# A change to a kernel

A Trainium2 kernel in raw Bass. Each change is traced through the code before it is run; then its result is given, and at the end why.

## The inputs

From the reference program:

~~~python
D_MODEL = 2048
BATCH = 1
SEQ = 256
DEPTH = 1
HEAD_DIM = 64
N_MIXERS = 4
HEADS_PER_MIXER = 8
GROUP_WIDTH = HEADS_PER_MIXER * HEAD_DIM
MIX_WIDTH = N_MIXERS * GROUP_WIDTH
N_HEADS_TOTAL = N_MIXERS * HEADS_PER_MIXER
SCALE = HEAD_DIM ** -0.5
REL_BUCKETS = 32
REL_MAX_DIST = 2048
DILATED_CONFIGS = ((128, 1), (512, 4), (2048, 16))
SWA_WINDOW = 128
SWA_KV_HEADS = 2
MOBA_BLOCK = 256
MOBA_TOPK = 3
NSA_KV_HEADS = 2
NSA_CMP_BLOCK = 32
NSA_CMP_STRIDE = 16
NSA_CMP_HIDDEN = 128
NSA_SLC_BLOCK = 64
NSA_SLC_TOPN = 16
NSA_WINDOW = 512
BAND_BLOCK = 128
QUERY_CHUNK = 64
N_EXPERTS = 16
N_EXPERT_GROUPS = 4
TOPK_GROUPS = 1
TOPK_EXPERTS = 2
D_EXPERT = 512
NORM_EPS = 1e-6
NEG_INF = -1e30
KV_B = SWA_KV_HEADS * HEAD_DIM
KV_D = NSA_KV_HEADS * HEAD_DIM
IN_COLS = sum(IN_SIZES)
D_HYENA = D_MODEL // 2
HYENA_GROUPS = 8
HYENA_ORDER = 2
HYENA_SHORT = 3
FILTER_EMB = 33
FILTER_ORDER = 64
FAST_DECAY = 0.3
SLOW_DECAY = 1.5
DECAY_TARGET = 1e-2
MOD_SHIFT = 0.0
N_DIR = 2
def setup_inputs(seed=0):
    out = dict(first_inputs(seed))
    for name, value in second_inputs(seed + 1).items():
        if name != "x":
            out[name + "_2"] = value
    return out
def setup_inputs(seed=0):
    import zlib
    import numpy as np
    out = dict(_drawn_inputs(seed))
    spreads = {}
    factors = {'norm1_g': 5.647, 'nsa_pe_k': 2.715, 'sinks': 8.0, 'mix_norm_g': 7.234, 'norm2_g': 4.425}
    for name, (base, spread) in spreads.items():
        noise = np.random.default_rng([zlib.crc32(name.encode()), seed]).standard_normal(out[name].shape)
        drawn = base * np.exp(spread * noise) if base else spread * noise
        out[name] = __import__('jax').numpy.asarray(drawn.astype(out[name].dtype))
    for name, factor in factors.items():
        out[name] = (out[name] * factor).astype(out[name].dtype)
    return out
~~~

## The kernel

This version passes the check below. Parts that the changes do not touch are left out, as marked.

~~~python
import math
from contextlib import ExitStack
import numpy as np
import concourse.bass as bass
from concourse import mybir
F32 = mybir.dt.float32
F32R = mybir.dt.float32r
ACT = mybir.ActivationFunctionType
ALU = mybir.AluOpType
AX = mybir.AxisListType.X
P = 128
T = 256
TH = T // P
D = 2048
DC = D // P
# ... lines 16 to 18 left out
HALF = UNIT // 2
ARENA = 14400
SLOTS = 4
SCALE = HD ** -0.5
EPS = 1e-6
NEG = -1e30
TINY = float(np.finfo(np.float32).tiny)
N_EXP = 16
# ... lines 27 to 32 left out
ADA_UNITS = 5 * DC
# ... lines 34 to 51 left out
PHASES = [
    ("a_q", 4), ("a_k", 4), ("a_v", 4), ("c_q", 4), ("c_k", 4), ("c_v", 4), ("b_q", 4), ("small", 8),
    ("d_q", 4), ("mix_part", 12), ("mix_out", 4), ("moe", 12 * N_EXP), ("hyena", 24), ("sgu_u", 8), ("sgu_v", 8),
    ("gate_hy", 16), ("branch_hy", 8), ("gate_sgu", 16), ("branch_sgu", 8), ("out2", 16),
    ("ffn_in0", 32), ("ffn_down0", 16), ("ffn_in1", 32), ("ffn_down1", 16), ("ffn_in2", 24), ("ffn_down2", 12),
# ... lines 57 to 70 stand in the diff
FFN_BLOCKS = (4, 4, 3)
# ... lines 72 to 98 left out
def shape_tables():
# ... lines 100 to 136 left out
    lo, hi = math.log(1e-2) / 1.5, math.log(1e-2) / 0.3
# ... lines 138 to 141 left out
    order = np.zeros((P, 384), f)
    order[:, 0:256] = np.arange(256)[None, :]
    order[:, 256:384] = np.arange(P)[:, None] < np.arange(P)[None, :]
    return dict(order=order, tab=tab, onehot=onehot, owner=owner, dft_k=dft_k, dft_z=dft_z, zt=zt, decay=decay)
class Chain:
    def __init__(self, engine, sem):
        self.engine, self.sem, self.n, self.off = engine, sem, 0, 0
# ... lines 149 to 157 left out
def two_blocks(nc, d, out):
    with ExitStack() as ctx:
# ... lines 160 to 168 left out
        h_hi, h_lo = h_two[:, 0, :, :], h_two[:, 1, :, :]
# ... lines 170 to 177 left out
        ones = sb("ones", [P, P])
        mod = sb("mod", [P, 6 * DC])
        gain = sb("gain", [P, DC])
        stat = sb("stat", [P, 160])
# ... lines 182 to 184 left out
        route = sb("route", [P, 8], mybir.dt.int32)
        def at(off, *shape, parts=P):
            assert off + int(np.prod(shape)) <= ARENA
            v = arena[0:parts, off:off + int(np.prod(shape))]
            if len(shape) == 2:
                v = v.rearrange("p (a b) -> p a b", a=shape[0])
            if len(shape) == 3:
                v = v.rearrange("p (a b c) -> p a b c", a=shape[0], b=shape[1])
            return v
        ident = tab[:, TAB_ID:TAB_ID + P]
# ... lines 195 to 199 left out
        ps = ctx.enter_context(nc.psum_tensor("ps", [P, 8, 512], F32))
# ... lines 201 to 203 left out
        def sem(name):
            if name not in sems:
                sems[name] = ctx.enter_context(nc.semaphore(name))
            return sems[name]
        landed = [sem(f"landed{s}") for s in range(SLOTS)]
        ada_done, hi_ready, lo_ready, half_done = sem("ada_done"), sem("hi_ready"), sem("lo_ready"), sem("half_done")
        mod_ready = sem("mod_ready")
# ... lines 211 to 249 left out
        xhat, hf = at(0, TH, D), at(4096, DC, T)
# ... lines 251 to 257 left out
        g_tok, hid_tok = at(10496, TH, 512), at(11520, TH, 512)
        ro = 12000
        comb_sorted, comb_slot = at(12752, TH, N_EXP), at(12784, 4, 8)
# ... lines 261 to 266 stand in the diff
        hs_hi, hs_lo = (r[:, 8:16, :].rearrange("p a (b n) -> p (a b) n", n=P) for r in (r_hi, r_lo))
# ... lines 268 to 291 left out
        def run_groups(engine, phase, body, per_iter=1, before=None, after=None, unrolled=False):
# ... lines 293 to 315 left out
        def _(sp):
# ... lines 317 to 375 left out
            for t in range(16):
                for k in share(t):
                    part_weight(k)
                if t < FOURTH_HALVES - GAP_ASIDES:
# ... lines 380 to 388 stand in the diff
                    quarter = sp_units[bass.ds(first, 8)].rearrange("(j w) p n -> w p j n", w=2)[u // 4][:, :, u % 4 * 512:u % 4 * 512 + 512]
                    sp.dma_start(raw[:, n % SLOTS, :].rearrange("p (j n) -> p j n", j=4), quarter).then_inc(landed[n % SLOTS], 16)
                else:
                    sp.dma_start(raw[:, n % SLOTS, :], sp_units[bass.ds(first + u, 1)].rearrange("a p n -> (a p) n"))\
                        .then_inc(landed[n % SLOTS], 16)
            stream(group_base("hyena"), group_base("ffn_in0"))
            for part in range(3):
                for n in range(SIZE[f"ffn_in{part}"]):
# ... lines 397 to 399 left out
                    sp.wait_ge(lo_ready, 2 * unit - 6)
                    sp.dma_start(raw[:, n % SLOTS, :].rearrange("p (j n) -> p j n", j=4), quarter).then_inc(landed[n % SLOTS], 16)
                stream(group_base(f"ffn_down{part}"), group_base(f"ffn_down{part}") + SIZE[f"ffn_down{part}"] // SLOTS)
            for n in range(2 * TH):
                h, cut = n // 2, slice(n % 2 * HALF, (n % 2 + 1) * HALF)
                sp.wait_ge(sem("y_ready"), n + 1)
                sp.dma_start(out[0, h * P:(h + 1) * P, cut], x[:, h, cut]).then_inc(sem("y_stored"), 16)
            sp.wait_ge(sem("y_stored"), 32 * TH)
        @block.gpsimd
        def _(pool):
            def load(name, *pairs):
                for dst, src in pairs:
                    pool.dma_start(dst, src).then_inc(sem(name), 16)
# ... lines 413 to 431 left out
            pool.wait_ge(sem("norm_lo"), norm_count("h1", "lo", 4))
# ... lines 433 to 439 left out
            load("ld_cmp", (w1v, d["w1v"]), (w2c, d["w2kv"]), (peT, d["pe"]))
            pool.wait_ge(sem("att_out"), 16 * 2)
            toeplitz(1, toep2)
            load("ld_cmp", (w1k, d["w1k"]))
# ... lines 444 to 459 stand in the diff
                    pool.wait_ge(sem("spec_ready"), 4 * b)
                else:
                    pool.wait_ge(sem("seq_t"), 9)
                    load("ld_dftz", (at(2560, 2048), d["dft_z"]))
# ... lines 464 to 467 left out
            pool.wait_ge(sem("cols_added"), 2 + 8)
            load("ld_rowf", (row, d["norm_final_g"].partition_broadcast(P)))
        @block.scalar
        def _(act):
            def hi(g, k):
# ... lines 473 to 478 left out
                act.activation(dst, src, ACT.Copy).then_inc(hi_ready, 1)
# ... lines 480 to 483 left out
            def phase(name, step=None, per_iter=1, unrolled=False):
                def body(g, i, final):
                    for k in range(8 * per_iter):
                        if not (final and k + 3 >= 8 * per_iter):
                            hi(g, k + 3)
                        if step:
                            step(g, i, k)
                run_groups(act, name, body, per_iter, unrolled=unrolled)
            def done(g, k):
                act.wait_ge(half_done, 8 * g + (k + 1))
            def copy(dst, src):
                return act.activation(dst, src, ACT.Copy)
# ... lines 496 to 515 left out
            def norm_root(name, ready, width, src, junk, unit=None):
                if name != "h1":
                    act.activation(stat[:, 159:160], ones[:, 0:1], ACT.Sqrt)
                for h in range(1 if name in SHARED else TH):
                    if h == 0:
                        act.wait_ge(sem(ready[0]), ready[1])
                    act.activation(junk[:, h, 0:width], src[:, h, 0:width], ACT.Square,
                                   accum_out=stat[:, h:h + 1]).then_inc(sem("norm_sq"), 1)
                act.wait_ge(sem("norm_ms"), norm_count(name, "ms", 1))
                act.activation(stat[:, 4:6], stat[:, 2:4], ACT.Sqrt).then_inc(sem("norm_rt"), 1)
                if unit is not None:
                    act.wait_ge(sem("norm_rs"), norm_count(name, "rs", 1))
                    act.activation(unit[:, 0, :], src[:, 0, :], ACT.Copy, scale=stat[:, 6:7]).then_inc(sem("norm_xa"), 1)
# ... lines 529 to 532 left out
                    act.wait_ge(sem("norm_f"), norm_count(name, "f", c // 4 + 1))
# ... lines 534 to 580 left out
            def exps(first, n, sink, beside=None, dst=None, partial=False):
                if beside:
                    g, heads = group_base(beside), heads_out(dst, "q_out", lambda s: 6 + s % 2)
                for t in range(n + 1):
                    if partial and t % 6 == 4:
                        part_out(t // 6 + 1)
                    if t < n:
# ... lines 588 to 594 left out
                        for h, (lo, w) in enumerate(((0, 128), (128, 256))):
                            act.activation(prob[:, t % 2, lo:lo + w], ps[:, t % 2, lo:lo + w], ACT.Exp,
                                           scale=SCALE, bias=stat[:, 8 + 2 * (t % 2) + h:9 + 2 * (t % 2) + h],
                                           accum_out=stat[:, 120 + 2 * (t % 4) + h:121 + 2 * (t % 4) + h]).then_inc(sem("att_p"), 1)
# ... lines 599 to 651 left out
            copy(c_fourth, c_row).then_inc(sem("c_moved"), 1)
# ... lines 653 to 659 left out
            for r in range(4):
# ... lines 661 to 663 left out
                copy(cpT[0:N_CMP, :], ps[0:N_CMP, 3, :]).then_inc(sem("cmp_pt"), 1)
# ... lines 665 to 669 left out
            norm_root("mixD", ("att_out", 82), 512, mix, mix_junk)
            act.wait_ge(sem("aside_done"), ASIDE_HALVES)
            for q in range(4):
# ... lines 673 to 688 stand in the diff
                hi(gm, 1)
            norm_hi("hs", h_hi, DC, hf, 0, moe_hi)
            hi(gm, 2)
# ... lines 692 to 704 stand in the diff
                if late_at(kk) == 0:
                    load_mod(late_slot, (kk - LATE_FROM) // 5 + ADA_UNITS)
                if kk == LATE_FROM + 2:
                    act.wait_ge(sem("ld_c"), 16)
                    act.activation(late_c, late_c, ACT.Silu).then_inc(sem("c_ready"), 1)
                if k == 2 and p:
                    hidden_hi(p - 1)
# ... lines 712 to 722 stand in the diff
                    copy(row[:, q * 512:(q + 1) * 512], ps[:, 3, :]).then_inc(sem("row_ready"), 1)
                if k == 18 and p % 4 == 3 and p < 15:
                    s = p // 4
                    act.wait_ge(half_done, 8 * gm + moe_at(p) + 16)
                    copy(hs_hi, h_hi[:, :, bass.ds(P * tile_of[s], P)]).then_inc(sem("hs_hi"), 1)
# ... lines 728 to 736 left out
            for name, sem_name, src, junk, sums in (("x1", "x_moe", x, at(4096, TH, D), stat[:, 0:2]),
                                                    ("h2", "x1_rows", xhat, under_r[:, :, D:2 * D], squares)):
                for h in range(TH):
                    act.wait_ge(sem(sem_name), h + 1)
                    act.activation(junk[:, h, :], src[:, h, :], ACT.Square, accum_out=sums[:, h:h + 1]).then_inc(sem("norm_sq"), 1)
            act.wait_ge(sem("norm_ms"), norm_count("x1", "ms", 1))
            act.activation(stat[:, 84:86], stat[:, 82:84], ACT.Sqrt).then_inc(sem("norm_rt"), 1)
            act.wait_ge(sem("norm_ms"), norm_count("h2", "ms", 1))
            act.activation(stat[:, 4:6], stat[:, 2:4], ACT.Sqrt).then_inc(sem("norm_rt"), 1)
            act.wait_ge(sem("norm_rs"), norm_count("h2", "rs", 1))
            act.activation(xhat[:, 0, :], xhat[:, 0, :], ACT.Copy, scale=stat[:, 6:7]).then_inc(sem("norm_xa"), 1)
# ... lines 748 to 792 left out
            def gate_step(g, i, k):
                n = 8 * i + k
                if n == LN_AT[2]:
                    act.wait_ge(sem("ln_var"), 1)
                    act.activation(stat[:, 4:6], stat[:, 2:4], ACT.Sqrt).then_inc(sem("ln_rt"), 1)
                first_gate(g, i, k)
                if 0 <= n - GATED_AT < 8:
                    h = n - GATED_AT
                    act.wait_ge(sem("ysgu_f"), h + 1)
                    copy(r_hi[:, 8 + h, :], yf[:, h % 2, :]).then_inc(sem("ysgu_hi"), 1)
# ... lines 803 to 807 left out
            def merged_hi(g, i, k):
                act.wait_ge(sem("merged_f"), 8 * i + k + 5)
                copy(h_hi[:, bass.ds(8 * i + k, 1), :], mf[:, k % 2:k % 2 + 1, :]).then_inc(sem("merged_hi"), 1)
            phase("branch_sgu", merged_hi)
# ... lines 812 to 821 stand in the diff
                    if k == 2 and i:
                        ffn_hi(q0 + i - 1, i - 1)
# ... lines 824 to 831 stand in the diff
                phase(f"ffn_in{part}", ffn_step, per_iter=2, unrolled=True)
                phase(f"ffn_down{part}", last_step, per_iter=2 if FFN_BLOCKS[part] == 4 else 3, unrolled=True)
            norm("y", ("cols_added", SHARED["y"]), spread=False)
        @block.vector
        def _(dve):
            ch = Chain(dve, sem("dve_chain"))
            def lo(g, k):
# ... lines 839 to 843 left out
                dve.tensor_tensor(low, src, high, ALU.subtract).then_inc(lo_ready, 1)
            def phase(name, step=None, per_iter=1, links=0, early=None, unrolled=False):
                def body(g, i, final):
                    for k in range(8 * per_iter):
                        if early:
                            early(i, k)
                        if not (final and k + 3 >= 8 * per_iter):
                            lo(g, k + 3)
                        if isinstance(g, int) and 8 * g + k < GAP_AT:
                            aside(8 * g + k)
                        if step:
                            step(g, i, k)
                before = (lambda i: ch.enter(i, links)) if links else None
                run_groups(dve, name, body, per_iter, before, ch.leave if links else None, unrolled)
# ... lines 858 to 866 left out
            def norm_unit(name, width, src, spread, xh):
                if name in SHARED:
                    dve.wait_ge(sem("cols_added"), SHARED[name])
                    ch(dve.tensor_tensor_reduce(xhat[:, 1, :], src[:, 1, :], src[:, 1, :], 1.0, 0.0, ALU.mult, ALU.add, stat[:, 1:2]))
                dve.wait_ge(sem("norm_sq"), norm_count(name, "sq", 1 if name in SHARED else 2))
                dve.tensor_scalar(stat[:, 2:4], stat[:, 0:2], 1.0 / width, EPS, ALU.mult, ALU.add).then_inc(sem("norm_ms"), 1)
                dve.wait_ge(sem("norm_rt"), norm_count(name, "rt", 1))
                if spread and width == D:
                    dve.reciprocal(stat[:, 6:8], stat[:, 4:6]).then_inc(sem("norm_rs"), 1)
                    dve.wait_ge(sem("norm_rs"), norm_count(name, "rs", 1))
                else:
                    ch(dve.reciprocal(stat[:, 6:8], stat[:, 4:6]))
                if not spread:
                    return
                for h in range(1 if width == D else 0, TH):
                    dve.tensor_scalar(xh[:, h, 0:width], src[:, h, 0:width], stat[:, 6 + h:7 + h], None, ALU.mult)\
                        .then_inc(sem("norm_xh"), 1)
            def norm_split(name, dst, tiles, f, first, gain, bias, split=True, early=None, early_at=7):
                def low(c):
                    dve.wait_ge(sem("norm_hi"), norm_count(name, "hi", c // 4 + 1))
                    dve.tensor_tensor(dst[1][:, first + c:first + c + 4, :], f[:, c:c + 4, :],
                                      dst[0][:, first + c:first + c + 4, :].bitcast(F32), ALU.subtract)\
                        .then_inc(sem("norm_lo"), 1)
                for c in range(tiles):
                    if c % 2 == 0:
                        dve.wait_ge(sem("norm_t"), norm_count(name, "t", c // 2 + 1))
                    src_ps = ps[:, TURN_BANKS.get(name, range(4))[c // 2 % 4], (c % 2) * T:(c % 2 + 1) * T]
                    if bias is None:
                        ins = dve.tensor_scalar(f[:, c, :], src_ps, gain[:, c:c + 1], None, ALU.mult)
                    else:
                        ins = dve.tensor_scalar(f[:, c, :], src_ps, gain[:, c:c + 1], bias[:, c:c + 1], ALU.mult, ALU.add)
                    if c % 4 == 3:
                        ins.then_inc(sem("norm_f"), 1)
                        dve.wait_ge(sem("norm_f"), norm_count(name, "f", c // 4 + 1))
                        if split and c >= 7:
                            low(c - 7)
                        if early and c == early_at:
                            early()
                if split:
                    low(tiles - 4)
# ... lines 907 to 1003 left out
            def gated_norm_gain(section, name):
                ch(dve.scalar_tensor_tensor(gain[:, :], mod[:, section * DC:(section + 1) * DC], 1.0, col(name, DC),
                                            ALU.add, ALU.mult))
# ... lines 1007 to 1148 left out
            dve.wait_ge(mod_ready, 3 * DC // 4)
# ... lines 1150 to 1153 left out
            def gate_diag(q):
                if q == 0:
                    dve.wait_ge(mod_ready, ADA_UNITS // 4 + LATE_UNITS)
                else:
                    dve.wait_ge(sem("row_mm"), DC + 4 * q)
                for c in range(4 * q, 4 * q + 4):
                    dve.tensor_scalar(diag[:, c % 4, :], ident, mod[:, 5 * DC + c:5 * DC + c + 1], None, ALU.mult)\
# ... lines 1161 to 1179 stand in the diff
                    if not r or u % per_cb != per_cb - 1:
# ... lines 1181 to 1184 left out
                    for h in range(TH):
# ... lines 1186 to 1188 left out
                        ins = dve.tensor_tensor(o, o, acc_ps, ALU.add)
# ... lines 1190 to 1206 stand in the diff
            tri = tab[:, TAB_TRI:TAB_TRI + 16].rearrange("p (a b) -> p a b", a=4)
# ... lines 1208 to 1231 left out
            dve.wait_ge(sem("ld_router"), 48)
# ... lines 1233 to 1244 left out
            ch(dve.tensor_reduce(where[:, 0:1], where[:, 4:7], AX, ALU.add))
            ch(dve.tensor_scalar(where[:, 4:7], count_up[:, 0:3], where[:, 0:1], None, ALU.is_ge))
# ... lines 1247 to 1252 stand in the diff
                lo(gm, 0)
                lo(gm, 1)
            norm_split("hs", (h_hi, h_lo), DC, hf, 0, gain, mod[:, 3 * DC:4 * DC], early=moe_lo)
            lo(gm, 2)
            dve.wait_ge(sem("routed"), 1)
            group = [dve.value_load(route[0:1, s:s + 1], min_val=0, max_val=3) for s in range(4)]
# ... lines 1259 to 1262 left out
            ch(dve.tensor_copy(comb_slot[:, 0, :].rearrange("p (a e) -> p a e", a=TH), comb_sorted[:, :, bass.ds(4 * group[0], 4)]))
            flat = at(12752, TH * N_EXP)
# ... lines 1265 to 1276 stand in the diff
                dve.wait_ge(half_done, 8 * gm + kk + 1)
# ... lines 1278 to 1289 left out
            def expert_step(p, k, kk):
                if k == 3 and p:
                    hidden_lo(p - 1)
                if late_at(kk) == 4:
                    if kk == LATE_FROM + 4:
                        dve.wait_ge(sem("c_ready"), 2)
# ... lines 1296 to 1310 stand in the diff
                    down_out(p - 1, (k - 16) // 2, kk)
                if k == 18 and p % 4 == 3 and p < 15:
                    dve.wait_ge(half_done, 8 * gm + moe_at(p) + 16)
                    dve.tensor_copy(hs_lo, h_lo[:, :, bass.ds(P * tile_of[p // 4], P)]).then_inc(sem("hs_lo"), 1)
            def add_unsorted(cb):
                cut = slice(512 * cb, 512 * cb + 512)
                if cb == 0:
                    dve.wait_ge(sem("row_ready"), 8)
                for h in range(TH):
                    tmp = at(6144 + 512 * h, 512) if cb == 3 else at(10240, 512)
# ... lines 1321 to 1340 left out
            def scaled(name, row_sem, value, done_sem):
                norm(name, spread=False)
                dve.wait_ge(sem(row_sem), value)
                for n in range(2 * TH):
                    h, cut = n // 2, slice(n % 2 * HALF, (n % 2 + 1) * HALF)
# ... lines 1346 to 1353 left out
            dve.tensor_scalar(mean, stat[:, 0:2], 1.0 / D, EPS, ALU.mult, ALU.add).then_inc(sem("norm_ms"), 1)
            dve.wait_ge(sem("norm_ms"), norm_count("x1", "ms", 1))
            ch(dve.tensor_scalar(mean_eps, mean, EPS, None, ALU.mult))
            dve.wait_ge(sem("norm_sq"), norm_count("h2", "sq", 2))
            dve.scalar_tensor_tensor(stat[:, 2:4], squares, 1.0 / D, mean_eps, ALU.mult, ALU.add).then_inc(sem("norm_ms"), 1)
            dve.wait_ge(sem("norm_rt"), norm_count("h2", "rt", 1))
            dve.reciprocal(stat[:, 6:8], stat[:, 4:6]).then_inc(sem("norm_rs"), 1)
            dve.wait_ge(sem("norm_rs"), norm_count("h2", "rs", 1))
            dve.tensor_scalar(xhat[:, 1, :], xhat[:, 1, :], stat[:, 7:8], None, ALU.mult).then_inc(sem("norm_xh"), 1)
# ... lines 1363 to 1397 left out
            for b in range(4):
                o, q = divmod(b, 2)
                cut = slice(q * 512, (q + 1) * 512)
# ... lines 1401 to 1497 left out
            dve.wait_ge(sem("x1_rows"), 4)
# ... lines 1499 to 1510 stand in the diff
                def ffn_step(g, i, k, q0=q0):
                    if k == 3 and i:
# ... lines 1513 to 1522 stand in the diff
# ... lines 1523 to 1527 left out
        def _(pe):
            def mm(o, a, b, start=True, stop=True):
                return pe.matmul(o, a, b, start=start, stop=stop)
# ... lines 1531 to 1534 left out
            def keep_warm(n, bank):
                for _ in range(n):
                    mm(ps[:, bank, :].rearrange("p (a n) -> p a n", a=4), ident, ones[:, :].unsqueeze(1).broadcast_to([P, 4, P]))
# ... lines 1538 to 1541 left out
            def phase(name, step, per_iter=1, unrolled=False):
                def body(g, i, final):
                    for k in range(8 * per_iter):
                        pe.wait_ge(lo_ready, 8 * g + (k + 1))
                        step(g, i, k).then_inc(half_done, 1)
                run_groups(pe, name, body, per_iter, unrolled=unrolled)
# ... lines 1548 to 1624 left out
            def turn(name, tiles=DC, xh=xhat):
                pe.wait_ge(sem("norm_xh"), norm_count(name, "xh", 1 if tiles == DC else 2))
                if tiles == DC:
                    pe.wait_ge(sem("norm_xa"), norm_count(name, "xa", 1))
                for p in range(tiles // 2):
                    if p >= 4:
                        pe.wait_ge(sem("norm_f"), norm_count(name, "f", (p - 4) // 2 + 1))
                    for c in range(2):
                        for h in range(TH):
                            ins = pe.transpose(ps[:, TURN_BANKS.get(name, range(4))[p % 4], c * T + h * P:c * T + (h + 1) * P],
                                               xh[:, h, (2 * p + c) * P:(2 * p + c + 1) * P], ident)
                    ins.then_inc(sem("norm_t"), 1)
# ... lines 1637 to 1702 left out
            pe.wait_ge(sem("norm_f"), norm_count("mixA", "f", 1))
# ... lines 1704 to 1734 left out
            pe.wait_ge(sem("norm_f"), norm_count("mixC", "f", 1))
# ... lines 1736 to 1775 left out
            pe.wait_ge(sem("norm_f"), norm_count("mixB", "f", 1))
            attend(24, 16, lambda t: (slc if t < 8 else win)[0](t), lambda t: (slc if t < 8 else win)[1](t), qT2, partial=True)
            for c in range(DC):
# ... lines 1779 to 1781 left out
                mm(ps[:, ROW_BANKS[c // 4], (c % 4) * P:(c % 4 + 1) * P], ones[:, :], mix_diag[:, c, :]).then_inc(sem("row_mm"), 1)
            turn("mixD", 4, mix)
            keep_warm(3, 4)
            pe.wait_ge(sem("norm_lo"), norm_count("mixD", "lo", 1))
            def spread_row(q):
                for c in range(4 * q, 4 * q + 4):
                    pe.wait_ge(sem("diag_ready"), DC + c + 1)
                    mm(ps[:, 3, (c % 4) * P:(c % 4 + 1) * P], ones[:, :], diag[:, c % 4, :]).then_inc(sem("row_mm"), 1)
            def column_blocks(name, first, per_cb, src, hidden=None, unrolled=False, ready=None):
                def step(g, i, k):
                    u = k // 2
                    cb, kq = divmod(u, per_cb)
                    if k % 2 == 0 and kq == 0:
                        pe.wait_ge(sem("cols_added"), 2 * i + (first + cb + 1))
                    if ready and i == 0 and cb == 0 and k % 2 == 0:
                        pe.wait_ge(sem(ready), 4 * kq + 4)
                    if hidden is not None and i == 0:
# ... lines 1799 to 1805 stand in the diff
                cb = k // 2
                if k == 2:
# ... lines 1808 to 1824 stand in the diff
            mm(ps[:, 5, 0:4], before, mask[:, 0, :])
            mm(ps[:, 5, 4:8], ones[:, :], mask[:, 0, :], True, False)
            mm(ps[:, 5, 4:8], before, mask[:, 1, :], False, True)
# ... lines 1828 to 1832 left out
            pe.wait_ge(sem("hs_lo"), 2)
            for p in range(DC // 2):
                if p >= 4:
                    pe.wait_ge(sem("norm_f"), norm_count("hs", "f", (p - 4) // 2 + 1))
                for c in range(2):
                    for h in range(TH):
                        o, cut = ps[:, TURN_BANKS["hs"][p % 4], c * T:(c + 1) * T], slice(h * D + (2 * p + c) * P, h * D + (2 * p + c + 1) * P)
# ... lines 1840 to 1846 left out
            for a in range(TH):
                for h in range(TH):
                    ins = pe.transpose(ps[:, 4, (2 * a + h) * P:(2 * a + h + 1) * P], perm[:, h, a * P:(a + 1) * P], ident)
# ... lines 1850 to 1863 stand in the diff
                    c = 4 * (u % 4) + 2 * (k % 2) + j
                    for t in range(tiles):
                        bank = 2 * (u // 4) + t if p < 4 else 2 * (p % 2) + u // 4
                        src = H(c, t * P, (t + 1) * P) if p < 4 else (hs_hi[:, c, :], hs_lo[:, c, :])
                        ins = three(ps[:, bank, :], src, w(kk, j * 512, 512), c == 0, c == DC - 1)
                return ins
# ... lines 1870 to 1876 stand in the diff
                    pe.wait_ge(sem("down_out"), 16 + 4 * (q // 4 - 1))
# ... lines 1878 to 1882 left out
                                    f == 0 and (q < 4 or q % 4 == 0), f == 3 and (q < 4 or q % 4 == 3))
# ... lines 1884 to 1890 stand in the diff
                for k in range(16):
# ... lines 1892 to 1897 left out
                    if p == 0 and k < 8 and k % 2 == 0:
                        pe.wait_ge(sem("norm_lo"), norm_count("hs", "lo", k // 2 + 1))
# ... lines 1900 to 1950 left out
            for b in range(4):
                q = b % 2
                cut = slice(q * 512, (q + 1) * 512)
# ... lines 1954 to 2022 left out
            column_blocks("out2", 4, 4, H, ready="merged_lo")
# ... lines 2024 to 2038 stand in the diff
                    u = k // 2
# ... lines 2040 to 2048 stand in the diff
                phase(f"ffn_in{part}", gate_up, per_iter=2, unrolled=True)
                column_blocks(f"ffn_down{part}", 8 + 4 * part, FFN_BLOCKS[part], R, q0, unrolled=True)
# ... lines 2051 to 2121 left out
~~~

## The check

Each version is built for the chip and then run in the instruction-level simulator with its race detector on. The run must end, and the outputs must be finite and agree with the reference within bounds. A version can fail by a data race, a semaphore race, a deadlock, NaN or inf, wrong values, a read of memory that it has not written, or a refusal by the build. The simulator fills memory that was never written with NaN and refuses most reads of bytes that still belong to an earlier tile.

## Change 1, to the kernel above

~~~diff
--- before.py
+++ after.py
@@ -57,14 +57,14 @@
 ]
 NORMS = [("h1", 16), ("mixA", 4), ("mixC", 4), ("mixB", 4), ("mixD", 4), ("hm", 16), ("hs", 16), ("x1", 0), ("h2", 16), ("hf", 16), ("y", 0)]
 TURN_BANKS = {"h2": (4, 5, 6, 7), "hs": (2, 3, 6, 7), "hf": (4, 5, 6, 7)}
-SHARED = {"hm": 2 + 4, "hf": 2 + 8, "y": 2 + 20}
+SHARED = {"hf": 2 + 8, "y": 2 + 20}
 def norm_count(name, kind, n):
     for other, tiles in NORMS:
         if other == name:
             return n
         made = {"sq": 2 - (other in SHARED), "ms": 1, "rt": 1, "rs": tiles == 16, "xa": tiles == 16,
                 "xh": 2 * (tiles > 0) - (tiles == 16), "t": tiles // 2, "f": tiles // 4, "hi": tiles // 4, "lo": tiles // 4}
-        if (other == "hm" and kind in ("hi", "lo")) or (other == "hs" and kind not in ("t", "f", "hi", "lo")):
+        if (other == "hm" and kind not in ("ms", "rt", "rs")) or (other == "hs" and kind not in ("t", "f", "hi", "lo")):
             continue
         n += made[kind]
 FFN_TILES = (16, 16, 12)
@@ -261,6 +261,8 @@
         start_of, where = at(12816, 4), at(12820, 8)
         place, spot = at(12828, TH, 4), at(12836, TH)
         count_up, before = at(12864, T), at(13120, P)
+        router_wg, router_part, router_sum = at(13248, DC, 16), at(13504, DC, 16), at(13760, 16)
+        router_shift, mixed_sums = at(13776, 16), stat[:, 136:144]
         xs_hi, xs_lo = r_hi.rearrange("p c n -> p (c n)"), r_lo.rearrange("p c n -> p (c n)")
         perm_r = [n_hi.rearrange("p c n -> p (c n)")[:, 0:T], n_lo.rearrange("p c n -> p (c n)")[:, 0:T]]
         perm, perm_t = at(13248, TH, T), at(13760, TH, T)
@@ -380,9 +382,11 @@
                     aside(used + 3)
                     used += 1
             sp.wait_ge(sem("routed"), 1)
-            group = [sp.value_load(route[0:1, s:s + 1], min_val=0, max_val=3) for s in range(4)]
+            group = []
             for n in range(SIZE["moe"]):
                 p, u = moe_unit(n)
+                if p // 4 == len(group):
+                    group.append(sp.value_load(route[0:1, p // 4:p // 4 + 1], min_val=0, max_val=3))
                 sp.wait_ge(lo_ready, 2 * (BASE["moe"] + n) - 6)
                 first = 48 * group[p // 4] + (ADA_UNITS + BASE["moe"] + 12 * (p % 4))
                 if u < 8:
@@ -444,16 +448,16 @@
             pool.wait_ge(sem("cmp_hidden"), 2)
             toeplitz(3, toep)
             pool.wait_ge(sem("aside_done"), ASIDE_HALVES)
+            load("ld_router", (at(ro, DC, 16), d["router_w"]), (at(ro + 256, 16), d["router_bias"].partition_broadcast(P)))
             load("ld_x", (x[:, 1, :], x_rows[:, 1, :]))
             pool.wait_ge(sem("att_out"), 82)
             load("ld_x", (x[:, 0, :], x_rows[:, 0, :]))
             pool.wait_ge(sem("norm_lo"), norm_count("mixD", "lo", 1))
-            load("ld_router", (at(ro, DC, 16), d["router_w"]), (at(ro + 256, 16), d["router_bias"].partition_broadcast(P)),
-                 (at(12864, 384), d["order"]))
+            load("ld_router", (at(12864, 384), d["order"]))
             pool.wait_ge(sem("norm_lo"), norm_count("hs", "lo", 4))
             pool.wait_ge(half_done, 8 * group_base("moe") + 6)
             load("ld_c", (late_c, d["c_row"].partition_broadcast(P)))
-            pool.wait_ge(sem("moe_t"), N_EXP)
+            pool.wait_ge(sem("hidden_t"), N_EXP)
             load("ld_rowg", (row_x1, d["final_g"].partition_broadcast(P)))
             for b in range(4):
                 if b:
@@ -673,16 +677,28 @@
                 act.wait_ge(sem("row_mm"), 4 * q + 4)
                 copy(mix_row[:, 512 * q:512 * q + 512], ps[:, ROW_BANKS[q], :]).then_inc(sem("row_ready"), 1)
             norm_hi("mixD", r_hi, 4, mixf, 12)
-            phase("mix_out")
-            norm_root("hm", ("cols_added", SHARED["hm"]), D, x, xhat, xhat)
+            act.activation(stat[:, 159:160], ones[:, 0:1], ACT.Sqrt)
+            def turned_out(cb):
+                for h in range(TH):
+                    act.wait_ge(sem("mixed_t"), 2 * cb + h + 1)
+                    copy(hf[:, 4 * cb:4 * cb + 4, h * P:(h + 1) * P], ps[:, h, :].rearrange("p (c n) -> p c n", c=4))\
+                        .then_inc(sem("mixed_out"), 1)
+                    act.activation(xhat[:, h, 512 * cb:512 * cb + 512], x[:, h, 512 * cb:512 * cb + 512], ACT.Square,
+                                   accum_out=mixed_sums[:, 4 * h + cb:4 * h + cb + 1]).then_inc(sem("mixed_sq"), 1)
+            def mixed_step(g, i, k):
+                if k in (4, 6):
+                    turned_out(k // 2 - 2)
+            phase("mix_out", mixed_step)
+            for cb in range(2, 4):
+                turned_out(cb)
+            act.wait_ge(sem("norm_ms"), norm_count("hm", "ms", 1))
+            act.activation(stat[:, 4:6], stat[:, 2:4], ACT.Sqrt).then_inc(sem("norm_rt"), 1)
+            act.activation(stat[:, 159:160], ones[:, 0:1], ACT.Sigmoid)
+            act.wait_ge(sem("router_ready"), 2)
+            act.activation(at(ro + 272, TH, 16), at(ro + 304, TH, 16), ACT.Sigmoid).then_inc(sem("affinity"), 1)
+            act.wait_ge(sem("norm_rs"), norm_count("hm", "rs", 1))
             for h in range(TH):
-                if h:
-                    act.wait_ge(sem("norm_xh"), norm_count("hm", "xh", 1))
-                else:
-                    act.wait_ge(sem("norm_xa"), norm_count("hm", "xa", 1))
-                copy(xs_hi[:, h * D:(h + 1) * D], xhat[:, h, :]).then_inc(sem("hs_hi"), 1)
-            act.wait_ge(sem("router_mm"), 1)
-            act.activation(at(ro + 272, TH, 16), ps[:, 6:8, 0:16], ACT.Sigmoid).then_inc(sem("affinity"), 1)
+                act.activation(xs_hi[:, h * D:(h + 1) * D], x[:, h, :], ACT.Copy, scale=stat[:, 6 + h:7 + h]).then_inc(sem("hs_hi"), 1)
             gm = group_base("moe")
             def moe_hi():
                 hi(gm, 0)
@@ -692,13 +708,13 @@
             act.wait_ge(sem("routed"), 1)
             tile_of = [act.value_load(route[0:1, 4 + s:5 + s], min_val=0, max_val=1) for s in range(3)]
             def hidden_hi(q):
-                act.wait_ge(sem("moe_t"), q + 1)
+                act.wait_ge(sem("hidden_t"), q + 1)
                 if q < 4:
                     for t in range(TH):
                         ins = copy(r_hi[:, 0:4, t * P:(t + 1) * P], ps[:, 4 + t, :].rearrange("p (f n) -> p f n", f=4))
                 else:
                     ins = copy(r_hi[:, 0:4, 0:P], ps[:, 2 * (q % 2), :].rearrange("p (f n) -> p f n", f=4))
-                ins.then_inc(sem("moe_hi"), 1)
+                ins.then_inc(sem("hidden_hi"), 1)
             def expert_step(p, k, kk):
                 if kk == 0:
                     act.wait_ge(sem("norm_lo"), norm_count("hs", "lo", 4))
@@ -712,11 +728,11 @@
                 if k == 7:
                     done(gm, kk)
                     if p:
-                        act.wait_ge(sem("moe_pair"), p)
+                        act.wait_ge(sem("hidden_pair"), p)
                     if p < 4:
-                        act.activation(g_tok[:, :, :], ps[:, 0:2, :], ACT.Silu).then_inc(sem("moe_silu"), 1)
+                        act.activation(g_tok[:, :, :], ps[:, 0:2, :], ACT.Silu).then_inc(sem("hidden_silu"), 1)
                     else:
-                        act.activation(g_tok[:, 0, :], ps[:, 2 * (p % 2), :], ACT.Silu).then_inc(sem("moe_silu"), 1)
+                        act.activation(g_tok[:, 0, :], ps[:, 2 * (p % 2), :], ACT.Silu).then_inc(sem("hidden_silu"), 1)
                 if p in ROW_EXPERTS and k == 6:
                     q = ROW_EXPERTS.index(p)
                     act.wait_ge(sem("row_mm"), DC + 4 * q + 4)
@@ -812,10 +828,10 @@
             phase("out2", per_iter=2, unrolled=True)
             norm("hf", ("cols_added", SHARED["hf"]))
             def ffn_hi(q, b):
-                act.wait_ge(sem("ffn_t"), q + 1)
+                act.wait_ge(sem("hidden_t"), N_EXP + q + 1)
                 for h in range(TH):
                     ins = copy(r_hi[:, 4 * b:4 * b + 4, h * P:(h + 1) * P], ps[:, 6 + h, :].rearrange("p (f n) -> p f n", f=4))
-                ins.then_inc(sem("ffn_hi"), 1)
+                ins.then_inc(sem("hidden_hi"), 1)
             for part in range(3):
                 q0 = sum(FFN_BLOCKS[:part])
                 def ffn_step(g, i, k, q0=q0):
@@ -824,8 +840,8 @@
                     if k == 7:
                         done(g, k)
                         if q0 + i:
-                            act.wait_ge(sem("ffn_pair"), q0 + i)
-                        act.activation(g_tok[:, :, :], ps[:, 0:2, :], ACT.Silu).then_inc(sem("ffn_silu"), 1)
+                            act.wait_ge(sem("hidden_pair"), N_EXP + q0 + i)
+                        act.activation(g_tok[:, :, :], ps[:, 0:2, :], ACT.Silu).then_inc(sem("hidden_silu"), 1)
                 def last_step(g, i, k, part=part, q0=q0):
                     if i == 0 and k == 2:
                         ffn_hi(q0 + FFN_BLOCKS[part] - 1, FFN_BLOCKS[part] - 1)
@@ -1161,19 +1177,31 @@
                         .then_inc(sem("diag_ready"), 1)
             dve.wait_ge(sem("row_ready"), 4)
             dve.wait_ge(sem("ld_x"), 48)
+            def router_gain():
+                dve.wait_ge(mod_ready, ADA_UNITS // 4)
+                dve.wait_ge(sem("ld_router"), 32)
+                gated_norm_gain(4, "norm2")
+                w = at(ro, DC, 16)
+                ch(dve.tensor_tensor(router_wg, w, gain[:, :].unsqueeze(2).broadcast_to([P, DC, 16]), ALU.mult))
+                ch(dve.tensor_tensor(router_part, w, mod[:, 3 * DC:4 * DC].unsqueeze(2).broadcast_to([P, DC, 16]), ALU.mult))
+                dve.tensor_reduce(router_sum, router_part.rearrange("p c e -> p e c"), AX, ALU.add).then_inc(sem("router_ready"), 1)
             def add_mixed(g, i, k):
                 if k % 2 == 0:
                     return
                 cb = k // 2
+                if cb == 0:
+                    router_gain()
+                if cb == 2:
+                    dve.wait_ge(sem("router_mm"), 1)
+                    ch(dve.tensor_copy(router_shift, ps[:, 2, 16:32]))
                 cut = slice(512 * cb, 512 * cb + 512)
                 done(g, k)
                 for h in range(TH):
                     tmp = at(10976 + 512 * h, 512)
                     ch(dve.tensor_tensor(tmp, abc_sum[:, h, cut], ps[:, 4 + 2 * (cb % 2) + h, :], ALU.add))
                     ch(dve.tensor_tensor(tmp, tmp, mix_row[:, cut], ALU.mult))
-                    ins = dve.tensor_tensor(x[:, h, cut], x[:, h, cut], tmp, ALU.add)
-                ins.then_inc(sem("cols_added"), 1)
-            phase("mix_out", add_mixed, links=16)
+                    dve.tensor_tensor(x[:, h, cut], x[:, h, cut], tmp, ALU.add).then_inc(sem("cols_added" if h else "first_added"), 1)
+            phase("mix_out", add_mixed)
             def add_cols(first, per_cb):
                 def step(g, i, k):
                     u, r = divmod(k, 2)
@@ -1190,17 +1218,20 @@
                         if h:
                             ins.then_inc(sem("cols_added"), 1)
                 return step
-            dve.wait_ge(mod_ready, ADA_UNITS // 4)
-            gated_norm_gain(4, "norm2")
-            norm_unit("hm", D, x, True, xhat)
-            norm_split("hm", (h_hi, h_lo), DC, hf, 0, gain, mod[:, 3 * DC:4 * DC], split=False)
-            for h in range(TH):
-                dve.wait_ge(sem("hs_hi"), h + 1)
-                dve.tensor_tensor(xs_lo[:, h * D:(h + 1) * D], xhat[:, h, :], xs_hi[:, h * D:(h + 1) * D].bitcast(F32), ALU.subtract)\
-                    .then_inc(sem("hs_lo"), 1)
             aff, score, beat, tie = at(ro + 272, 32), at(ro + 304, 32), at(ro + 336, 128), at(ro + 464, 128)
             rank, sel = at(ro + 592, 32), at(ro + 624, 32)
             gsc, gbeat, gtie, grank, wsum = at(ro + 656, 8), at(ro + 664, 32), at(ro + 696, 32), at(ro + 728, 8), at(ro + 736, 2)
+            dve.wait_ge(sem("mixed_sq"), 8)
+            ch(dve.tensor_reduce(stat[:, 0:2], mixed_sums.rearrange("p (h c) -> p h c", h=TH), AX, ALU.add))
+            dve.tensor_scalar(stat[:, 2:4], stat[:, 0:2], 1.0 / D, EPS, ALU.mult, ALU.add).then_inc(sem("norm_ms"), 1)
+            dve.wait_ge(sem("norm_rt"), norm_count("hm", "rt", 1))
+            dve.reciprocal(stat[:, 6:8], stat[:, 4:6]).then_inc(sem("norm_rs"), 1)
+            dve.wait_ge(sem("norm_rs"), norm_count("hm", "rs", 1))
+            dve.wait_ge(sem("router_mm"), 2)
+            for h in range(TH):
+                ins = dve.scalar_tensor_tensor(score[:, 16 * h:16 * h + 16], ps[:, 2 + h, 0:16], stat[:, 6 + h:7 + h], router_shift,
+                                               ALU.mult, ALU.add)
+            ins.then_inc(sem("router_ready"), 1)
             dve.wait_ge(sem("affinity"), 1)
             ch(dve.tensor_tensor(score.rearrange("p (h e) -> p h e", h=2), aff.rearrange("p (h e) -> p h e", h=2),
                                  at(ro + 256, 16).unsqueeze(1).broadcast_to([P, 2, 16]), ALU.add))
@@ -1247,6 +1278,10 @@
             ch(dve.tensor_tensor(where[:, 1:4], where[:, 4:7], count_up[:, 0:3], ALU.add))
             dve.tensor_copy(route[0:1, 0:7], where[0:1, 0:7]).then_inc(sem("routed"), 1)
             for h in range(TH):
+                dve.wait_ge(sem("hs_hi"), h + 1)
+                dve.scalar_tensor_tensor(xs_lo[:, h * D:(h + 1) * D], x[:, h, :], stat[:, 6 + h:7 + h],
+                                         xs_hi[:, h * D:(h + 1) * D].bitcast(F32), ALU.mult, ALU.subtract).then_inc(sem("hs_lo"), 1)
+            for h in range(TH):
                 dve.tensor_scalar(perm[:, h, :], count_up, spot[:, h:h + 1], None, ALU.is_equal).then_inc(sem("perm_ready"), 1)
             gm = group_base("moe")
             def moe_lo():
@@ -1265,12 +1300,12 @@
             for s in range(1, 4):
                 ch(dve.tensor_copy(comb_slot[:, s, 0:4], flat[:, bass.ds(16 * tile_of[s - 1] + 4 * group[s], 4)]))
             def hidden_lo(q):
-                dve.wait_ge(sem("moe_hi"), q + 1)
+                dve.wait_ge(sem("hidden_hi"), q + 1)
                 for t in range(TH if q < 4 else 1):
                     bank, o = 4 + t if q < 4 else 2 * (q % 2), slice(t * P, (t + 1) * P)
                     ins = dve.tensor_tensor(r_lo[:, 0:4, o], ps[:, bank, :].rearrange("p (f n) -> p f n", f=4),
                                             r_hi[:, 0:4, o].bitcast(F32), ALU.subtract)
-                ins.then_inc(sem("moe_lo"), 1)
+                ins.then_inc(sem("hidden_lo"), 1)
             def down_out(q, cb, kk):
                 if q >= 4 and q % 4 != 3:
                     return
@@ -1296,15 +1331,15 @@
                     late_modulation((kk - LATE_FROM) // 5)
                 if k == 15:
                     done(gm, kk)
-                    dve.wait_ge(sem("moe_silu"), p + 1)
+                    dve.wait_ge(sem("hidden_silu"), p + 1)
                     if p:
-                        dve.wait_ge(sem("moe_t"), p)
+                        dve.wait_ge(sem("hidden_t"), p)
                     for t in range(TH if p < 4 else 1):
                         bank = 2 + t if p < 4 else 2 * (p % 2) + 1
                         ins = dve.scalar_tensor_tensor(hid_tok[:, t, :], g_tok[:, t, :],
                                                        comb_slot[:, p // 4, 4 * t + p % 4:4 * t + p % 4 + 1], ps[:, bank, :],
                                                        ALU.mult, ALU.mult)
-                    ins.then_inc(sem("moe_pair"), 1)
+                    ins.then_inc(sem("hidden_pair"), 1)
                 if p + 1 in ROW_EXPERTS and k == 10:
                     gate_diag(ROW_EXPERTS.index(p + 1))
                 if k >= 16 and k % 2:
@@ -1499,12 +1534,12 @@
             phase("out2", add_cols(4, 4), per_iter=2, unrolled=True)
             norm("hf", gain=col("normffn2", DC))
             def ffn_lo(q, b):
-                dve.wait_ge(sem("ffn_hi"), q + 1)
+                dve.wait_ge(sem("hidden_hi"), N_EXP + q + 1)
                 for h in range(TH):
                     o = slice(h * P, (h + 1) * P)
                     ins = dve.tensor_tensor(r_lo[:, 4 * b:4 * b + 4, o], ps[:, 6 + h, :].rearrange("p (f n) -> p f n", f=4),
                                             r_hi[:, 4 * b:4 * b + 4, o].bitcast(F32), ALU.subtract)
-                ins.then_inc(sem("ffn_lo"), 1)
+                ins.then_inc(sem("hidden_lo"), 1)
             for part in range(3):
                 q0, per_cb = sum(FFN_BLOCKS[:part]), FFN_BLOCKS[part]
                 adds = add_cols(8 + 4 * part, per_cb)
@@ -1513,10 +1548,10 @@
                         ffn_lo(q0 + i - 1, i - 1)
                     if k == 15:
                         done(g, k)
-                        dve.wait_ge(sem("ffn_silu"), q0 + i + 1)
+                        dve.wait_ge(sem("hidden_silu"), N_EXP + q0 + i + 1)
                         if q0 + i:
-                            dve.wait_ge(sem("ffn_t"), q0 + i)
-                        dve.tensor_tensor(hid_tok[:, :, :], g_tok[:, :, :], ps[:, 2:4, :], ALU.mult).then_inc(sem("ffn_pair"), 1)
+                            dve.wait_ge(sem("hidden_t"), N_EXP + q0 + i)
+                        dve.tensor_tensor(hid_tok[:, :, :], g_tok[:, :, :], ps[:, 2:4, :], ALU.mult).then_inc(sem("hidden_pair"), 1)
                 def last_step(g, i, k, q0=q0, per_cb=per_cb, adds=adds):
                     if i == 0 and k == 3:
                         ffn_lo(q0 + per_cb - 1, per_cb - 1)
@@ -1799,7 +1834,7 @@
                         if k == 2:
                             turn_hidden(hidden + per_cb - 1)
                         if cb == 0 and k % 2 == 0:
-                            pe.wait_ge(sem("ffn_lo"), hidden + kq + 1)
+                            pe.wait_ge(sem("hidden_lo"), N_EXP + hidden + kq + 1)
                     return token_major(k, kq, per_cb, 4 + 2 * (cb % 2), src)
                 phase(name, step, per_iter=2 if per_cb == 4 else 3, unrolled=unrolled or ready is not None)
             def mixed_step(g, i, k):
@@ -1808,17 +1843,42 @@
                     pe.wait_ge(sem("row_ready"), 4)
                 if k % 2 == 0:
                     pe.wait_ge(sem("cols_added"), cb + 1)
+                if k == 3:
+                    pe.wait_ge(sem("router_ready"), 1)
+                    mm(ps[:, 2, 16:32], ones[:, :], router_sum).then_inc(sem("router_mm"), 1)
+                if k in (4, 6):
+                    for h in range(TH):
+                        turn_mixed(cb - 2, h)
+                if k in (5, 7):
+                    for h in range(TH):
+                        router(cb - 2, h)
                 return token_major(k, 3, 4, 4 + 2 * (cb % 2), R, 3)
+            def turn_mixed(cb, h):
+                if h == 0:
+                    pe.wait_ge(sem("first_added"), cb + 1)
+                else:
+                    pe.wait_ge(sem("cols_added"), 2 + cb + 1)
+                if cb:
+                    pe.wait_ge(sem("mixed_out"), 2 * (cb - 1) + h + 1)
+                for c in range(4):
+                    ins = pe.transpose(ps[:, h, c * P:(c + 1) * P], x[:, h, (4 * cb + c) * P:(4 * cb + c + 1) * P], ident)
+                ins.then_inc(sem("mixed_t"), 1)
+            def router(cb, h):
+                pe.wait_ge(sem("mixed_out"), 2 * cb + h + 1)
+                for c in range(4 * cb, 4 * cb + 4):
+                    ins = mm(ps[:, 2 + h, 0:16], hf[:, c, h * P:(h + 1) * P], router_wg[:, c, :], c == 0, c == DC - 1)
+                return ins
             phase("mix_out", mixed_step)
-            keep_warm(8, 0)
-            turn("hm")
+            for h in range(TH):
+                turn_mixed(2, h)
+            for h in range(TH):
+                router(2, h)
+                turn_mixed(3, h)
+            for h in range(TH):
+                ins = router(3, h)
+            ins.then_inc(sem("router_mm"), 1)
+            keep_warm(6, 4)
             pe.wait_ge(sem("ld_router"), 48)
-            for c in range(DC):
-                if c % 4 == 0:
-                    pe.wait_ge(sem("norm_f"), norm_count("hm", "f", c // 4 + 1))
-                for h in range(TH):
-                    ins = mm(ps[:, 6 + h, 0:16], hf[:, c, h * P:(h + 1) * P], at(ro, DC, 16)[:, c, :], c == 0, c == DC - 1)
-            ins.then_inc(sem("router_mm"), 1)
             keep_warm(3, 5)
             pe.wait_ge(sem("group_mask"), 1)
             mask = at(ro + 728, TH, 4)
@@ -1850,14 +1910,14 @@
             ins.then_inc(sem("perm_turned"), 1)
             gm = group_base("moe")
             def turn_hidden(q):
-                pe.wait_ge(sem("moe_pair"), q + 1)
+                pe.wait_ge(sem("hidden_pair"), q + 1)
                 if 1 <= q < 4:
                     pe.wait_ge(sem("down_out"), 4 * (q - 1) + 3)
                 for t in range(TH if q < 4 else 1):
                     for f in range(4):
                         ins = pe.transpose(ps[:, 4 + t if q < 4 else 2 * (q % 2), f * P:(f + 1) * P],
                                            hid_tok[:, t, f * P:(f + 1) * P], ident)
-                ins.then_inc(sem("moe_t"), 1)
+                ins.then_inc(sem("hidden_t"), 1)
             def gate_up(p, k, kk):
                 u, tiles = k // 2, TH if p < 4 else 1
                 for j in range(2):
@@ -1870,7 +1930,7 @@
             def down(q, k, kk):
                 cb = k // 2
                 if k == 0:
-                    pe.wait_ge(sem("moe_lo"), q + 1)
+                    pe.wait_ge(sem("hidden_lo"), q + 1)
                 if k % 2 == 0 and q < 4 and 4 * q + cb >= 2:
                     pe.wait_ge(sem("down_out"), 4 * q + cb - 1)
                 if k == 0 and q >= 4 and q % 4 == 0:
@@ -1884,7 +1944,7 @@
                 return ins
             for p in range(N_EXP):
                 if p:
-                    pe.wait_ge(sem("moe_pair"), p)
+                    pe.wait_ge(sem("hidden_pair"), p)
                 if p >= 4 and p % 4 == 0:
                     pe.wait_ge(sem("hs_hi"), TH + p // 4)
                     pe.wait_ge(sem("hs_lo"), TH + p // 4)
@@ -2024,15 +2084,15 @@
             keep_warm(5, 0)
             turn("hf")
             def turn_hidden(q):
-                pe.wait_ge(sem("ffn_pair"), q + 1)
+                pe.wait_ge(sem("hidden_pair"), N_EXP + q + 1)
                 if q:
-                    pe.wait_ge(sem("ffn_lo"), q)
+                    pe.wait_ge(sem("hidden_lo"), N_EXP + q)
                 if q in (4, 8):
                     pe.wait_ge(sem("cols_added"), 2 + 8 + q)
                 for h in range(TH):
                     for f in range(4):
                         ins = pe.transpose(ps[:, 6 + h, f * P:(f + 1) * P], hid_tok[:, h, f * P:(f + 1) * P], ident)
-                ins.then_inc(sem("ffn_t"), 1)
+                ins.then_inc(sem("hidden_t"), 1)
             for part in range(3):
                 q0 = sum(FFN_BLOCKS[:part])
                 def gate_up(g, i, k, q0=q0):
@@ -2040,9 +2100,9 @@
                     if q0 + i == 0 and k < 8 and k % 2 == 0:
                         pe.wait_ge(sem("norm_lo"), norm_count("hf", "lo", k // 2 + 1))
                     if k == 0 and q0 + i:
-                        pe.wait_ge(sem("ffn_silu"), q0 + i)
+                        pe.wait_ge(sem("hidden_silu"), N_EXP + q0 + i)
                     if k == 8 and q0 + i:
-                        pe.wait_ge(sem("ffn_pair"), q0 + i)
+                        pe.wait_ge(sem("hidden_pair"), N_EXP + q0 + i)
                     if k == 2 and i:
                         turn_hidden(q0 + i - 1)
                     return token_major(k, u % 4, 4, 2 * (u // 4), H)
~~~

### Trace

1. Diff in order.
- Tables: `SHARED` loses "hm", and `norm_count` keeps only ms/rt/rs for "hm".
- New arena views: `router_wg` 13248..13504, `router_part` ..13760, `router_sum` ..13776, `router_shift` ..13792, plus `mixed_sums` = stat 136:144.
- SP: `group` is filled lazily from `route`.
- Pool: `ld_router` is split, two DMAs early and `order` late; `moe_t` becomes `hidden_t`.
- ACT: `turned_out` copies banks 0/1 to `hf` and squares into `xhat` during mix_out. Sqrt, Sigmoid from SBUF and scaled `xs_hi` follow.
- moe_*/ffn_* semaphores merge into hidden_* with an `N_EXP` offset.
- DVE: `router_gain`, a read of `ps[:, 2, 16:32]`, `first_added`, no `links`; then new statistics, logits and a later `xs_lo`.
- PE: shift matmul into bank 2 cols 16:32, transposes into banks 0/1, router sums in banks 2/3 cols 0:16, `keep_warm(6, 4)`.

2. Norm counts. For "hm" the new code increments norm_ms once, norm_rt once and norm_rs once. `turn("hm")`, `norm_split("hm")`, norm_sq, norm_xa and norm_xh are gone. The condition `kind not in ("ms", "rt", "rs")` skips exactly those, so "hs", "x1" and "h2" count correctly.

3. Merged semaphores. Each p in 0..15 gives one `hidden_silu`, one `hidden_pair`, one `hidden_t`, one `hidden_hi` and one `hidden_lo`, so each stands at 16 when FFN q=0 begins. FFN waits for q=0 are `N_EXP + 0 + 1` = 17 for `hidden_t`, and 17 for pair in `turn_hidden`. For q=4, `hidden_lo` is awaited at 20, the increments of q=0..3. Pool's wait for 16 is the old point. These counts agree.

4. Could mix_out deadlock?
- DVE k=1 runs `lo(g, 4)`, then `router_gain` (mod_ready 20, ld_router 32), which gives router_ready 1.
- PE k=3 waits router_ready 1 and gives router_mm 1. PE k=4 waits cols_added 3, produced by DVE k=1 (base 2), and `first_added` 1.
- It gives mixed_t 2, which ACT k=4 needs. PE k=5 needs mixed_out 1 and 2 from ACT k=4.
- PE k=6 needs cols_added 4, from DVE k=3, and mixed_out 1, 2; ACT k=6 follows. DVE k=5 needs router_mm 1, already issued at PE k=3.
- At the tail PE needs cols_added 5, then 6, and mixed_out up to 8.
- ACT gives mixed_sq 8; DVE gives norm_ms; ACT gives norm_rt; DVE gives norm_rs, then waits router_mm 2 and gives router_ready 2. ACT's Sigmoid waits for that. No cycle shows.

5. Chain without `links`. mix_out has 4 units, 8 halves, hence one trip of a body of 8. The old 16 links are 4·2·2; there are now 20. The lines of `Chain` and `run_groups` are left out; with one trip a static count is consistent.

6. Arithmetic. Logit = rs·(x·(gain·w)) + sum(shift·w). `ones` times `router_sum` puts the partition sum on every row. `hf[:, 4*cb:4*cb+4, h*P:(h+1)*P]` receives four transposes of 128 columns, and `router` reads chunk c with `router_wg[:, c, :]`. `score` at 12304 is read by Sigmoid as (2,16), into 12272, the `aff` view. `xs_hi + xs_lo` equals x·rs. Values are right.

7. Arena overlaps. `tmp` covers 10976..12000 and ends where the router weights start. `perm` (13248..13760) overwrites `router_wg` only after DVE waited router_mm 2. `perm_t` overwrites `router_shift` later still. `order` covers 12864..13248 and stops below `router_wg`. The places of `abc_sum` and `mix_row`, and whatever used 12000..12272 before the early DMA, are left out, as are other users of stat 136:144; nothing is claimed there.

8. `ld_router` at 32: could the third DMA's increments meet it? The third is issued after norm_lo for mixD, and no wait on the first two precedes it. The Trainium skill's DMA page warns that in-flight DMAs sharing one semaphore can fill each other's counts before all data has landed. The first two are issued before the `att_out` 82 wait, far earlier, yet no printed line orders their completion before the third's issue. This is a possible fault, narrow in time; whether Pool's completions are taken as ordered by the detector is not shown.

9. Bank 2 accumulation. PE k=3 writes 16:32 with start. At k=5 `router(0, 0)` starts on 0:16, which clears bits over the whole bank. Does that hurt the shift? Only bits are cleared, not data, and the shift is a finished single matmul. The groups in cols 0:16 of banks 2 and 3 then accumulate c=1..15 with no other start in those banks. The numbers survive.

10. Bank 2 access in time. DVE k=5 runs
`dve.wait_ge(sem("router_mm"), 1)` and `ch(dve.tensor_copy(router_shift, ps[:, 2, 16:32]))`,
after the six vector operations of cb=1, which themselves wait for half 3. PE k=5 runs `router(0, h)`, writing `ps[:, 2, 0:16]`. What does PE wait for before it?
- lo_ready for half 5, which DVE issues at its k=2.
- mixed_out 1, from ACT k=4, which depends on mixed_t 1.
- mixed_t 1 depends on first_added 1, from DVE k=1.
- cols_added 3 and 3 (k=4 body and h=1 transpose), also DVE k=1.

None of these follows the DVE copy. The next PE waits that need later DVE work are lo_ready for half 6 and then cols_added 4, both at k=6 and both still before the copy. So the TensorE write and the VectorE read of bank 2, all four quadrants, are unordered. The columns are disjoint (0:16 against 16:32). The Trainium skill's PSUM page says accesses by two engines to one bank and quadrant collide even at disjoint columns, and that guarding must be by bank.

11. Other banks. ACT reads banks 0/1 after mixed_t, and PE rewrites them after the matching mixed_out. DVE reads banks 2/3 for the logits after router_mm 2, when PE has moved to bank 4. `keep_warm(6, 4)` follows `turn_mixed(3, 1)` with cols_added 6, so DVE has finished banks 4..7. Only step 10 stays open.

12. SP's lazy loads. `p // 4 == len(group)` appends at p=0, 4, 8, 12, after `routed` 1, before `first` uses the entry. Sound.

13. Weighing. Counts, values and progress hold. The unordered bank 2 pair in step 10 exists on every schedule as a missing order, and comes before anything else. It escapes only if ordering is judged by bytes. The `ld_router` wait is second and less certain. The forecast is a PSUM bank conflict, with a pass as the near alternative.

Verdict before the run: it fails with a data race (chance of passing: 46 in 100).

### Result

The version failed with a data race.

~~~text
PsumBankConflict: PSUM bank conflict (core 0): DVE READ(ps) and the earlier PE WRITE(ps) both use PSUM bank 2, partitions 0-31, and nothing orders them: the earlier instruction is PE instruction #2740 and engine DVE is only synchronized with PE instructions through #2716.
Prior Instruction I-13669 :  PE Matmult out=[dt.float32@ps_set+1024:[[4096, 128], [1, 16]]] in=[dt.float32@arena_set+13296:[[14400, 128], [1, 16]], dt.float32@arena_set+4864:[[14400, 128], [1, 128]]] start_tensor_calc=False stop_tensor_calc=False tile_size=(128, 128) tile_position=(0, 0) 
Current Instruction I-7194 : DVE TensorCopy wait:S[router_mm]>=1 out=[dt.float32@arena_set+13776:[[14400, 128], [1, 16]]] in=[dt.float32@ps_set+1040:[[4096, 128], [1, 16]]]  update:S[dve_chain]++1
~~~

## Trying a fix

Step 10 already found this fault. In bank 2 the DVE copy I-7194 reads columns 16:32 (`ps_set+1040`), while PE's I-13669, #2740, from `router` writes 0:16 (`ps_set+1024`); DVE is synchronized only through #2716. Step 8's missing order on `ld_router` is closed as well.

~~~diff
--- before.py
+++ after.py
@@ -454,4 +454,5 @@
             load("ld_x", (x[:, 0, :], x_rows[:, 0, :]))
             pool.wait_ge(sem("norm_lo"), norm_count("mixD", "lo", 1))
+            pool.wait_ge(sem("ld_router"), 32)
             load("ld_router", (at(12864, 384), d["order"]))
             pool.wait_ge(sem("norm_lo"), norm_count("hs", "lo", 4))
@@ -695,5 +696,5 @@
             act.activation(stat[:, 4:6], stat[:, 2:4], ACT.Sqrt).then_inc(sem("norm_rt"), 1)
             act.activation(stat[:, 159:160], ones[:, 0:1], ACT.Sigmoid)
-            act.wait_ge(sem("router_ready"), 2)
+            act.wait_ge(sem("router_ready"), 3)
             act.activation(at(ro + 272, TH, 16), at(ro + 304, TH, 16), ACT.Sigmoid).then_inc(sem("affinity"), 1)
             act.wait_ge(sem("norm_rs"), norm_count("hm", "rs", 1))
@@ -1192,7 +1193,8 @@
                 if cb == 0:
                     router_gain()
-                if cb == 2:
+                if cb == 1:
                     dve.wait_ge(sem("router_mm"), 1)
-                    ch(dve.tensor_copy(router_shift, ps[:, 2, 16:32]))
+                    dve.tensor_copy(router_shift, ps[:, 2, 16:32]).then_inc(sem("router_ready"), 1)
+                    dve.wait_ge(sem("router_ready"), 2)
                 cut = slice(512 * cb, 512 * cb + 512)
                 done(g, k)
@@ -1850,4 +1852,6 @@
                     for h in range(TH):
                         turn_mixed(cb - 2, h)
+                if k == 5:
+                    pe.wait_ge(sem("router_ready"), 2)
                 if k in (5, 7):
                     for h in range(TH):
~~~

The copy signals `router_ready` 2 and PE waits for it before `router(0, 0)`, so bank 2 changes hands in order. DVE's copy at k=3 needs only the shift matmul, issued before half 3 completes, so no cycle arises. The logits now bring the count to 3, which ACT awaits. Pool's wait for 32 orders the third load after the first two. The main risks are a second fault in left-out lines and one chain step fewer. Chance of passing: 80 in 100.

The patched version passed the check.

The patch cures the bank 2 fault: the signalled copy now precedes PE's first router write, and the run confirms the order and the counts (the patched version was not run on a chip). It gives up the freedom of PE's k=5 to start before DVE's k=3 copy, and of the third `ld_router` load to overlap the first two. The need of that Pool wait is not proven.

## Why change 1 failed

The deciding rule, which the Trainium skill's PSUM page gives, is that two engines must be kept apart by bank and quadrant, disjoint columns included. Before the change no shift was parked there: the router sums stood alone in banks 6 and 7, and ACT read them after the last matmul's `router_mm`. A chip is exposed too: where the accesses overlap, the page reports `PSUM_COLLISION` and wrong reads.

The trace in hindsight. The forecast of a failure was right, and step 10 decided it. Step 9's point, that clearing bits keeps the shift's data, holds and is separate from the conflict.

Step 3's total of 16 for each merged semaphore and step 12's order of p rest partly on left-out lines; the patched version ran with both unchanged. Its chain has 19 links in mix_out instead of step 5's 20, because its copy increments `router_ready` rather than going through `ch`, so it does not test 20 itself. Step 7's unseen overlaps drew no objection.

Step 8's doubt has a rule behind it: an increment that a wait did not count is safe if ordered after the wait, or after the increments that the wait counted. In the failing version no printed line gives the third `ld_router` load either order. The message there named only bank 2, and the patched version waits for 32 before that load, so neither run settles whether the check would have objected.

To carry over. When a small PSUM result is parked beside another matmul's columns, check that its read is ordered, on one side or the other, against every TensorE write to the same bank and quadrant, even at disjoint columns. A semaphore from the producing matmul orders only the earlier side.
